# A change to a kernel

A Trainium2 kernel in Tile for eight cores. Each change is traced through the code before it is run; then its result is given, and at the end why.

## The inputs

From the reference program:

~~~python
D_MODEL = 1024
BATCH = 1
SEQ = 512
DEPTH = 2
HEAD_DIM = 64
N_SB_HEADS = 12
SB_WIDTH = N_SB_HEADS * HEAD_DIM
N_MEM_HEADS = 4
MEM_WIDTH = N_MEM_HEADS * HEAD_DIM
MEM_TOKENS = 256
MIX_WIDTH = SB_WIDTH + MEM_WIDTH
POOL_WINDOWS = (2, 4, 8, 16)
N_POOL_GROUPS = len(POOL_WINDOWS)
POOL_WIDTH = SB_WIDTH
POOL_GROUP = POOL_WIDTH // N_POOL_GROUPS
D_FF = -(-8 * D_MODEL // (3 * 256)) * 256
SB_BLOCK = 128
N_A_LAYERS = DEPTH // 2
N_B_LAYERS = DEPTH - N_A_LAYERS
EPS = 1e-6
kernel_name = "yoco_pool_stickbreak_hybrid"
_drawn_inputs = setup_float32
def setup_float32(seed: int = 0) -> dict:
    key = jax.random.key(0)
    ks = jax.random.split(key, 24)
    f32 = jnp.float32
    out_gain = (2.0 * DEPTH) ** -0.5
    def w(k, shape, fan_in, gain=1.0):
        return jax.random.normal(k, shape, f32) * (gain * fan_in ** -0.5)
    def g(k, shape):
        return 1.0 + 0.05 * jax.random.normal(k, shape, f32)
    na, nb = N_A_LAYERS, N_B_LAYERS
    return {
        "x": jax.random.normal(ks[0], (BATCH, SEQ, D_MODEL), f32),
        "mem": jax.random.normal(ks[1], (BATCH, MEM_TOKENS, D_MODEL), f32),
        "mem_norm": g(ks[2], (D_MODEL,)),
        "a_norm_mix": g(ks[3], (na, D_MODEL)),
        "a_w_in": w(ks[4], (na, D_MODEL, MIX_WIDTH), D_MODEL),
        "a_w_group": w(ks[5], (na, N_POOL_GROUPS, POOL_GROUP, POOL_GROUP), POOL_GROUP),
        "a_scale": g(ks[6], (na, POOL_WIDTH)),
        "a_w_mem_kv": w(ks[7], (na, D_MODEL, 2 * MEM_WIDTH), D_MODEL),
        "a_w_out": w(ks[8], (na, MIX_WIDTH, D_MODEL), MIX_WIDTH, out_gain),
        "a_norm_ffn": g(ks[9], (na, D_MODEL)),
        "a_w_gu": w(ks[10], (na, D_MODEL, 2 * D_FF), D_MODEL),
        "a_w_down": w(ks[11], (na, D_FF, D_MODEL), D_FF, out_gain),
        "kv_norm": g(ks[12], (D_MODEL,)),
        "w_kv": w(ks[13], (D_MODEL, 2 * SB_WIDTH), D_MODEL),
        "b_norm_mix": g(ks[14], (nb, D_MODEL)),
        "b_w_q": w(ks[15], (nb, D_MODEL, MIX_WIDTH), D_MODEL),
        "b_w_mem_kv": w(ks[16], (nb, D_MODEL, 2 * MEM_WIDTH), D_MODEL),
        "b_w_out": w(ks[17], (nb, MIX_WIDTH, D_MODEL), MIX_WIDTH, out_gain),
        "b_norm_ffn": g(ks[18], (nb, D_MODEL)),
        "b_w_gu": w(ks[19], (nb, D_MODEL, 2 * D_FF), D_MODEL),
        "b_w_down": w(ks[20], (nb, D_FF, D_MODEL), D_FF, out_gain),
        "final_norm": g(ks[21], (D_MODEL,)),
    }
def setup_float32(seed=0):
    import zlib
    import numpy as np
    out = dict(_drawn_inputs(seed))
    spreads = {}
    factors = {'mem_norm': 8.0,
     'a_norm_mix': 3.14,
     'a_scale': 2.838,
     'a_norm_ffn': 2.81,
     'kv_norm': 4.167,
     'b_norm_mix': 8.0,
     'b_norm_ffn': 3.206}
    for name, (base, spread) in spreads.items():
        noise = np.random.default_rng([zlib.crc32(name.encode()), seed]).standard_normal(out[name].shape)
        drawn = base * np.exp(spread * noise) if base else spread * noise
        out[name] = __import__('jax').numpy.asarray(drawn.astype(out[name].dtype))
    for name, factor in factors.items():
        out[name] = (out[name] * factor).astype(out[name].dtype)
    return out
def setup_inputs():
    return {k: jnp.asarray(v).astype(jnp.bfloat16) for k, v in setup_float32(0).items()}
~~~

## The kernel

This version passes the check below. Parts that the changes do not touch are left out, as marked.

~~~python
from contextlib import ExitStack
import numpy as np
import ml_dtypes
from concourse import mybir
import concourse.bass as bass
BF = mybir.dt.bfloat16
F32 = mybir.dt.float32
HF = mybir.dt.float16
ALU = mybir.AluOpType
ACT = mybir.ActivationFunctionType
AXL = mybir.AxisListType
ALL = [list(range(8))]
AX = ("core_a", "core_b", "hbm")
EPS = 1e-6
NEG = -30000.0
FT = (128, 128, 96)
def input_shard_spec():
    return {"a_w_down": (None, AX, None), "b_w_down": (None, AX, None)}
def _tables():
    bf = ml_dtypes.bfloat16
    common = np.zeros((128, 592), np.float32)
    i = np.arange(128)
# ... lines 23 to 49 left out
def kernel(tc, ins, outs):
# ... lines 51 to 55 left out
    V, S, PE, G = nc.vector, nc.scalar, nc.tensor, nc.gpsimd
    def after(dma, inst):
        if inst is not None:
            tc.add_manual_dep(
                dma.ins,
                inst.ins.name,
                mybir.DependencyInfo(mybir.DependencyClass.Sync, mybir.DependencyReason.DATA),
                reason="hold a load back",
            )
# ... lines 65 to 70 left out
    ):
# ... lines 72 to 76 left out
        com = wp.tile([128, 592], BF, name="com")
        ident, tri = com[:, 0:128], com[:, 128:256]
        nones, ones = com[:, 256:384], com[:, 384:512]
        selh, sel = com[:, 512:544], com[:, 544:592]
        vt = wp.tile([64, 128], BF, name="vt")
        V.memset(vt[:], 0.0)
        vecs = ["a_norm_ffn", "kv_norm", "b_norm_mix", "b_norm_ffn"]
        fgb = wp.tile([128, 16], BF, name="fgb")
        x = ins["x"][0]
        front = wp.tile([128, 8192], BF, name="front", tag="wq")
# ... lines 87 to 89 left out
        front2 = wp.tile([128, 8192], BF, name="front2", tag="wo")
# ... lines 91 to 94 left out
        wg = wp.tile([96, 2, 192], BF, name="wg")
        band = wp.tile([128, 400], BF, name="band")
        mask = wp.tile([128, 16], BF, name="mask")
# ... lines 98 to 109 left out
        for n, nm in enumerate(("mem_norm", "a_norm_mix")):
            ld2(out=fgb[:, 8 * n : 8 * n + 8], in_=row(nm).rearrange("(p k) -> p k", k=8))
        def load_mem_w(nm, o):
            src = pk(ins[f"{nm}_w_mem_kv"][0]).rearrange("p k (j n) -> p (k j) n", j=2)
            ld(out=wkvm[:, 4 * o : 4 * o + 8].rearrange("p k a n -> p (k a) n"), in_=src[:, :, bass.ds(grp * 64, 64)])
        def load_up(nm, parts):
            if nm not in gu:
                gu[nm] = wp.tile([128, 8, 2, 352], BF, name=f"gu{nm}")
            src = ins[f"{nm}_w_gu"][0].rearrange("(k p) (t n) -> p k t n", p=128, t=2)
            for t, k, n, deps in parts:
                dma = ld(out=gu[nm][:, k : k + n, t], in_=src[:, k : k + n, t, bass.ds(pid * 352, 352)])
                for inst in deps:
                    after(dma, inst)
# ... lines 123 to 135 left out
        for n, nm in enumerate(vecs):
# ... lines 137 to 142 left out
        def load_down(nm, dep):
            wd[nm] = wp.tile([128, 3, 1024], BF, name=f"wd{nm}")
            ds = ins[f"{nm}_w_down"][0]
            after(ld(out=wd[nm][:, 0:2, :], in_=ds[0:256, :].rearrange("(j p) n -> p j n", p=128)), dep)
            after(ld(out=wd[nm][0:96, 2, :], in_=ds[256:352, :]), dep)
        wkv = wp.tile([128, 8, 1536], BF, name="wkv")
        ld(out=wkv[:, 0, :], in_=ins["w_kv"][0:128, :])
        def load_rows(dst, src, k, n, dep=None):
            after(ld(out=dst[:, k : k + n, :], in_=kp(src)[:, k : k + n, :]), dep)
        ld(out=mask[:], in_=mask_d[bass.ds(pid, 1), :, :].rearrange("o p n -> (o p) n"))
        id16 = wp.tile([128, 128], HF, name="id16")
        G.tensor_copy(id16[:], ident)
        eps = wp.tile([128, 1], F32, name="eps")
        V.memset(eps[:], EPS)
        forty = wp.tile([128, 1], F32, name="forty")
        V.memset(forty[:], 40.0)
        fg = wp.tile([128, 16], F32, name="fg")
        V.tensor_copy(fg[:], fgb[:])
        bc = lambda a, shape: a.unsqueeze(len(a.shape)).to_broadcast(shape)
        stat = ap.tile([128, 5], F32, name="stat")
        rst = ap.tile([128, 5], F32, name="rst")
        xT = ap.tile([128, 8, 256], HF, name="xT", tag="drecv0")
        mT = ap.tile([128, 8, 256], HF, name="mT", tag="drecv1")
        hT = ap.tile([128, 8, 16], HF, name="hT")
        def rms_rows(src, rows, col):
            junk = tp.tile([128, 1024], BF, name="junk", bufs=1)
            S.activation(junk[0:rows], src, ACT.Square, accum_out=stat[0:rows, col : col + 1])
            rstd_rows(rows, col)
        def rstd_rows(rows, col):
            S.activation(rst[0:rows, col : col + 1], stat[0:rows, col : col + 1], ACT.Ln, bias=eps[0:rows], scale=1.0 / 1024)
            S.activation(rst[0:rows, col : col + 1], rst[0:rows, col : col + 1], ACT.Exp, scale=-0.5)
        def flip(src, rows):
            ps = pb.tile([128, 8, rows], BF, name="big")
            sv = src.rearrange("p (j k) -> p k j", k=8)
            for k in range(8):
                PE.transpose(ps[:, k, :], sv[:, k, :], ident[0:rows, 0:rows])
            return ps
# ... lines 180 to 182 left out
        def scaled(dst, ps, col, rows):
            V.tensor_tensor(dst, ps[:], bc(fg[:, col : col + 8], [128, 8, rows]), op=ALU.mult)
        zeros = front2[:, 4608:5120]
        V.memset(zeros, 0.0)
        def warm(n, cols=512, src=None):
            ps = pb.tile([128, 512], F32, name="big")
            src = com if src is None else src
            for _ in range(n):
                PE.matmul(ps[:, 0:cols], src[:, 0:128], src[:, 0:cols], start=True, stop=True)
# ... lines 192 to 198 left out
        kvs = ap.tile([128, 2, 128], HF, name="kvs")
        kTa = ap.tile([64, 256], HF, name="kTa")
        qT = ap.tile([64, 256], HF, name="qT")
        def mem_kv(dst, o, pool, nm, t):
            ps = pool.tile([128, 128], F32, name=nm)
            for k in range(8):
                PE.matmul(
                    ps[:], mT[:, k, 128 * t : 128 * t + 128], wkvm[:, 4 * o + k].rearrange("p a b -> p (a b)"),
                    start=k == 0, stop=k == 7,
                )
            S.activation(dst[:, t, :], ps[:], ACT.Copy, scale=rst[:, 2 + t : 3 + t])
        def project(src, rows, c0):
            ps = pb.tile([rows, 256], F32, name="big")
            for k in range(8):
                PE.matmul(ps[:, c0:256], src[:, k, :], win[:, k, c0:256], start=k == 0, stop=k == 7)
            return ps
        def projected(ps, rows, t, col, c0):
            u[t] = ap.tile([rows, 256], HF, name=f"u{t}")
            S.activation(u[t][:, c0:256], ps[:, c0:256], ACT.Copy, scale=rst[0:rows, col : col + 1])
        ps = project(xT[:, :, 0:128], 128, 0)
        junk = tp.tile([128, 1024], BF, name="junk2", bufs=1)
# ... lines 220 to 229 left out
        ps = project(xT[:, :, 128:256], 128, 0)
# ... lines 231 to 234 left out
        ps = psm.tile([64, 128], HF, name="sm")
# ... lines 236 to 238 left out
        ps = psm.tile([64, 128], HF, name="sm")
        PE.transpose(ps[:], u[1][:, 0:64], id16[:])
        V.tensor_copy(qT[:, 128:256], ps[:])
        ps = psm.tile([64, 256], HF, name="sm")
# ... lines 243 to 245 left out
        slab = ap.tile([128, 2, 256], HF, name="slab")
        prT = ap.tile([128, 2, 256], HF, name="prT")
        class Softmax:
            def __init__(self, ps, scale):
                self.ps, self.scale = ps, scale
                self.mx = tp.tile([128, 1], F32, name="mx")
                self.nb = tp.tile([128, 1], F32, name="nb")
                V.tensor_reduce(self.mx[:], ps, axis=AXL.X, op=ALU.max)
                V.tensor_scalar(self.nb[:], self.mx[:], -scale, None, op0=ALU.mult)
            def exp(self):
                self.sm = tp.tile([128, 1], F32, name="smx")
                self.e = tp.tile([128, 256], HF, name="esm")
                S.activation(self.e[:], self.ps, ACT.Exp, bias=self.nb[:], scale=self.scale, accum_out=self.sm[:])
            def div(self):
                rs = tp.tile([128, 1], F32, name="rsx")
                pn = tp.tile([128, 256], HF, name="pn")
                V.reciprocal(rs[:], self.sm[:])
                V.tensor_scalar(pn[:], self.e[:], rs[:], None, op0=ALU.mult)
                return pn
        soft = []
        for t in range(2):
            ps = pb.tile([128, 256], F32, name="big")
            PE.matmul(ps[:], qT[:, 128 * t : 128 * t + 128], kTa[:], start=True, stop=True)
            soft.append(Softmax(ps[:], 0.125))
        pT = ap.tile([96, 2, 256], HF, name="pooledT")
        soft[0].exp()
        for c in range(2):
            sl = slice(64 + 96 * c, 160 + 96 * c)
            ps = pb.tile([96, 256], F32, name="big")
# ... lines 275 to 282 left out
        vps = psm.tile([128, 64], BF, name="sm")
        PE.transpose(vps[:], vt[:], ident[0:64, 0:64])
        gains = wp.tile([128, 64], F32, name="gains")
        V.tensor_copy(gains[:], vps[:])
        gain = {n: gains[:, 8 * j : 8 * j + 8] for j, n in enumerate(vecs)}
        pns = [soft[t].div() for t in range(2)]
        for t, (d0, dn) in enumerate(((0, 128), (128, 64))):
            ps = pb.tile([dn, 256], F32, name="big")
# ... lines 291 to 293 left out
        for t in range(2):
            pt = psm.tile([128, 2, 128], HF, name="sm")
# ... lines 296 to 298 left out
        xsend = ap.tile([128, 2, 2, 512], HF, name="xsend", tag="dsend0")
        pss = [pb.tile([128, 512], F32, name="big") for _ in range(4)]
        def out_project(t, ns=range(4)):
            for n in ns:
                c, b = n // 2, n % 2
                PE.matmul(
                    pss[n][:], slab[:, t, 128 * b : 128 * b + 128], woa[:, t, 512 * c : 512 * c + 512], start=t == 0, stop=t == 1,
                )
        out_project(0, (0, 1))
        ps_mem = psm.tile([128, 256], F32, name="sm")
# ... lines 309 to 313 left out
        def evac_send(dst, ps, n):
            o = dst[:, n // 2, n % 2, :]
            if n % 2 == 0:
                return S.activation(o, ps, ACT.Copy)
            return V.tensor_copy(o, ps)
        last = []
        def exchange(out, n, sent, **how):
            cc = last[0]
            inc = cc.remote_dma_broadcast_einops(out, sent, remote_sem=cc.sems[n], **how)
            cc.wait_inc(cc.sems[n], inc, acquire=[out])
        def all_to_all(recv, send, stream):
            with tc.collective(replica_groups=ALL, shared_outs=[recv[:]], sems=2, stream=stream) as cc:
                incs = [
                    cc.remote_dma_broadcast_einops(
                        wide(recv, c), wide(send, c), remote_sem=cc.sems[c], rearrange="R (S p) f -> S (R p) f"
                    )
                    for c in range(2)
                ]
                for c in range(2):
                    cc.wait_inc(cc.sems[c], incs[c], acquire=[wide(recv, c)])
        for n in range(4):
            x_sent = evac_send(xsend, pss[n][:], n)
        all4 = lambda t: t.rearrange("p c b n -> p (c b n)")
        wide = lambda t, c: t[:, c].rearrange("p b n -> p (b n)")
        xrecv = ap.tile([128, 2, 2, 512], HF, name="xrecv")
        all_to_all(xrecv, xsend, "M")
        def split(xn, nm):
            hi = ap.tile([128, 256], BF, name=f"hi{nm}", tag=f"hi{nm[-1]}")
            lo = ap.tile([128, 256], HF, name=f"lo{nm}", tag=f"lo{nm[-1]}")
            xf = xn.rearrange("p a b -> p (a b)")
            V.tensor_copy(hi[:], xf)
            V.tensor_tensor(lo[:], xf, hi[:], op=ALU.subtract)
            return hi, lo
        class Norm:
            def __init__(self, s, ps_x, nm):
                self.s, self.nm, self.ps, self.xg = s, nm, ps_x, []
            def square(self):
                self.sq = tp.tile([128, 8, 32], BF, name="sq")
                S.activation(self.sq[:], self.ps[:], ACT.Square)
            def gained(self, g, raw):
                j = len(self.xg)
                if raw:
                    xg = tp.tile([128, 8, 32], HF, name=f"h{self.s}{j}{self.nm}", tag=f"h{self.s}{j}")
                else:
                    xg = tp.tile([128, 8, 32], F32, name=f"xg{j}{self.s}", bufs=1)
                marks[f"hk{self.s}"] = V.tensor_tensor(xg[:], self.ps[:], bc(gain[g], [128, 8, 32]), op=ALU.mult)
                self.xg.append(xg)
                return xg
            def keep(self):
                self.xn = tp.tile([128, 8, 32], F32, name=f"xn{self.s}", bufs=1)
                S.activation(self.xn[:], self.ps[:], ACT.Copy)
            def sums(self):
                self.pss = psm.tile([128, 32], F32, name="sm")
                for k in range(8):
                    PE.matmul(self.pss[:], ones, self.sq[:, k, :], start=k == 0, stop=k == 7)
            def rstd(self):
                self.r = tp.tile([128, 32], F32, name=f"r{self.s}")
                S.activation(self.r[:], self.pss[:], ACT.Ln, bias=eps[:], scale=1.0 / 1024)
                S.activation(self.r[:], self.r[:], ACT.Exp, scale=-0.5)
            def sums_rows(self):
                self.pss = psm.tile([32, 1], F32, name="sm")
                for k in range(8):
                    PE.matmul(self.pss[:], self.sq[:, k, :], ones[:, 0:1], start=k == 0, stop=k == 7)
            def rstd_rows(self):
                self.r = tp.tile([32, 1], F32, name=f"rr{self.s}")
                S.activation(self.r[:], self.pss[:], ACT.Ln, bias=eps[0:32], scale=1.0 / 1024)
                S.activation(self.r[:], self.r[:], ACT.Exp, scale=-0.5)
            def out(self):
                h = tp.tile([128, 8, 32], HF, name=f"h{self.s}0{self.nm}", tag=f"h{self.s}0")
                marks[f"h{self.nm}{self.s}"] = V.tensor_tensor(
                    h[:], self.xg[0][:], self.r.unsqueeze(1).to_broadcast([128, 8, 32]), op=ALU.mult
                )
                return h
            def parts(self):
                return split(self.xn, f"{self.nm}{self.s}")
        def proj(ps_out, w, kslice, rhs_of_k, first):
            for k in range(8):
                mm = PE.matmul(ps_out, w[:, k, kslice], rhs_of_k(k), start=first and k == 0, stop=k == 7, skip_group_check=True)
            return mm
        def gather_h(s, h, nm):
            dst = ap.tile([128, 8, 256], HF, name=f"hall{nm}{s}", tag=f"hall{s}")
            with tc.collective(replica_groups=ALL, shared_outs=[dst[:]], sems=1, stream=s) as cc:
                inc = cc.remote_dma_broadcast_einops(
                    dst[:], h.rearrange("p k t -> p (k t)"), remote_sem=cc.sems[0], repeat="R p f -> S p R f"
                )
                cc.wait_inc(cc.sems[0], inc, acquire=[dst[:]])
            return dst
        blocked = lambda a: a.rearrange("p (b r i) -> p r b i", b=2, i=16)
        owned = lambda a: a.rearrange("p (r b i) -> p r b i", b=2, i=16)
        def ffn_up(s, nm):
            actT = acts[s] = ap.tile([128, 3, 256], HF, name=f"actT{nm}{s}", tag=f"actT{s}")
            hv = hall[s].rearrange("p r (k t) -> p r k t", k=8)
            last = None
            for j, sz in enumerate(FT):
                ps = pb.tile([128, 2, 256], F32, name="big")
# ... lines 409 to 418 left out
                e = tp.tile([128, 256], F32, name=f"e{s}")
                g = tp.tile([128, 256], F32, name=f"g{s}", bufs=1)
# ... lines 421 to 426 left out
                gup = tp.tile([128, 256], F32, name=f"gup{s}")
# ... lines 428 to 432 left out
        def stage_u(s, nm="b"):
            actT = acts[s] = ap.tile([128, 3, 256], HF, name=f"actT{nm}{s}", tag=f"actT{s}")
            hv = hall[s].rearrange("p r (k t) -> p r k t", k=8)
            for j, sz in enumerate(FT):
                for t in range(2):
                    if j == 2:
                        ps = pb.tile([128, 256], F32, name="big")
                        gps[s, j, t] = ps[:]
                    elif t == 0:
                        ps = pb.tile([128, 2, 256], F32, name="big")
# ... lines 443 to 449 left out
        def stage_s(s, j):
            sz = FT[j]
            e = tp.tile([128, 256], F32, name=f"e{s}")
            g = tp.tile([128, 256], F32, name=f"g{s}", bufs=1)
# ... lines 454 to 459 left out
            gup = tp.tile([128, 256], F32, name=f"gup{s}")
# ... lines 461 to 464 left out
        def stage_d(s, nm="b"):
            for j in (0, 1, 2):
                sz = FT[j]
                for n in range(4):
                    c, b = n // 2, n % 2
                    if j == 0:
                        dps[s, n] = pb.tile([128, 512], F32, name="big")
# ... lines 472 to 477 left out
        def stage_dv(s, nm="b"):
            dsend = ap.tile([128, 2, 2, 512], HF, name=f"dsend{nm}{s}", tag=f"dsend{s}")
            if nm == "a":
                drecv[s] = ap.tile([128, 2, 2, 512], HF, name=f"drecv{nm}{s}", tag=f"drecv{s}")
            for n in range(4):
                marks[f"dsend{nm}{s}"] = evac_send(dsend, dps[s, n][:], n)
                a2a = "R (S p) f -> S (R p) f"
                if nm == "a" and n == 3:
                    all_to_all(drecv[s], dsend, s)
                elif nm == "b" and n % 2:
                    exchange(wide(drecv[s], n // 2), 2 * s + n // 2, wide(dsend, n // 2), rearrange=a2a)
                yield
        gps, dps = {}, {}
        def flat(t):
            return t.rearrange("p a b -> p (a b)")
        def fold(ps, recv, rows):
            for c in range(2):
                for b in range(2):
                    for k in range(4):
                        mm = PE.matmul(
                            ps[:, 4 * c + k, 16 * b : 16 * b + 16], recv[:, c, b, 128 * k : 128 * k + 128], rows,
                            start=False, stop=c == 1 and b == 1 and k == 3, skip_group_check=True,
                        )
            return mm
        marks, xres, hall, drecv, acts = {}, {}, {}, {}, {}
        def stage_a(s):
            ps = psm.tile([128, 8, 32], F32, name="sm")
# ... lines 505 to 526 left out
        for s in range(2):
            t_ = ap.tile([128, 6, 2, 2, 16], HF, name=f"qbd{s}")
            V.memset(t_[:], 0.0)
            qbd.append(t_)
            t_ = ap.tile([128, 2, 2, 32], HF, name=f"qmb{s}")
            V.memset(t_[:], 0.0)
            qmb.append(t_)
        kall, vall, oBs, norms = {}, {}, {}, {}
        def stage_c(s):
            ps = psm.tile([128, 8, 32], F32, name="sm")
            for n, t in enumerate(xres[s]):
                PE.matmul(flat(ps), id16[:] if n else ident, t[:], start=n == 0, stop=False, skip_group_check=True)
            marks[f"x2{s}"] = fold(ps, drecv[s], sel[:, 16:32])
            yield
            norms[f"B{s}"] = n = Norm(s, ps, "B")
            n.gained("kv_norm", True)
            yield
            n.square()
            yield
            n.sums()
            yield
            n.rstd()
            n.r3 = n.r.rearrange("p (b i) -> p b i", b=2).unsqueeze(1).to_broadcast([128, 6, 2, 16])
            yield
        def stage_k(s):
            n = norms[f"B{s}"]
            hk = n.xg[0]
            ps = psm.tile([128, 6, 32], F32, name="sm")
# ... lines 555 to 557 left out
            ks = ap.tile([128, 16, 2, 6], HF, name=f"ks{s}")
# ... lines 559 to 561 left out
            kall[s] = ap.tile([128, 8, 192], HF, name=f"kall{s}")
            with tc.collective(replica_groups=ALL, shared_outs=[kall[s][:]], sems=1, stream=s) as cc:
                inc = cc.remote_dma_broadcast_einops(
                    kall[s][:], ks.rearrange("p i b m -> p (i b m)"), remote_sem=cc.sems[0], repeat="R p f -> S p R f"
                )
                cc.wait_inc(cc.sems[0], inc, acquire=[kall[s][:]])
            yield
        def stage_cx(s):
            n = norms[f"B{s}"]
            n.gained("b_norm_mix", True)
            yield
            n.keep()
            yield
        def stage_parts(s, nm):
            xres[s] = norms[f"{nm}{s}"].parts()
            yield
        def stage_q(s):
            n = norms[f"B{s}"]
            hq = n.xg[1]
            ps = psm.tile([128, 6, 32], F32, name="sm")
# ... lines 582 to 591 left out
            ps = psm.tile([128, 2, 32], F32, name="sm")
            for m in range(6, 8):
                proj(ps[:, m - 6, :], wq, slice(128 * m, 128 * m + 128), lambda k: hq[:, k, :], True)
            yield
            for h in range(2):
                pp = slice(64 * h, 64 * h + 64)
                V.tensor_tensor(qmb[s][pp, :, h, :], ps[pp, :, :], n.r[pp].unsqueeze(1).to_broadcast([64, 2, 32]), op=ALU.mult)
            yield
        def stage_v(s):
            n = norms[f"B{s}"]
            hk = n.xg[0]
            ps = psm.tile([128, 6, 32], F32, name="sm")
            for m in range(6):
                proj(ps[:, m, :], wkv, slice(768 + 128 * m, 896 + 128 * m), lambda k: hk[:, k, :], True)
                if m == 2:
                    yield
            yield
            vT = tp.tile([128, 6, 32], HF, name=f"vT{s}")
            V.tensor_tensor(vT[:], ps[:], n.r.unsqueeze(1).to_broadcast([128, 6, 32]), op=ALU.mult)
            yield
            pv = psm.tile([32, 768], HF, name="sm")
            for m2 in range(6):
                PE.transpose(pv[:, 128 * m2 : 128 * m2 + 128], vT[:, m2, :], id16[:])
            yield
            vs = ap.tile([32, 768], HF, name=f"vs{s}")
            marks[f"vs{s}"] = V.tensor_copy(vs[:], pv[:])
            for b in range(2):
                vall[2 * s + b] = ap.tile([128, 768], HF, name=f"vall{2 * s + b}")
            with tc.collective(replica_groups=ALL, shared_outs=[vall[2 * s][:], vall[2 * s + 1][:]], sems=1, stream=s) as cc:
                inc = 0
                for b in range(2):
                    inc += cc.remote_dma_broadcast_einops(
                        vall[2 * s + b][:], vs[16 * b : 16 * b + 16, :], remote_sem=cc.sems[0], repeat="R p f -> S (R p) f"
                    )
                cc.wait_inc(cc.sems[0], inc, acquire=[vall[2 * s][:], vall[2 * s + 1][:]])
            yield
        def stage_m(s):
            oBs[s] = oB = ap.tile([128, 8, 32], HF, name=f"oB{s}")
            ps = psm.tile([128, 256], F32, name="sm")
            for pr in range(2):
                PE.matmul(
                    ps[64 * pr : 64 * pr + 64, :], qmb[s][:, pr].rearrange("p a b -> p (a b)"), kTB[:, pr, :], start=True, stop=True
                )
            yield
            sf = Softmax(ps[:], 0.125)
            yield
            sf.exp()
            yield
            pn = sf.div()
            yield
            pt = psm.tile([128, 2, 128], HF, name="sm")
            for j in range(2):
                PE.transpose(pt[:, j, :], pn[:, 128 * j : 128 * j + 128], id16[:])
            yield
            pmT = tp.tile([128, 2, 128], HF, name=f"pmT{s}")
            V.tensor_copy(pmT[:], pt[:])
            yield
            ps = psm.tile([128, 2, 64], F32, name="sm")
            for pr in range(2):
                for j in range(2):
                    PE.matmul(
                        ps[:, pr, :], vB[:, j, 2 * pr : 2 * pr + 2, :].rearrange("p a b -> p (a b)"), pmT[:, j, 64 * pr : 64 * pr + 64],
                        start=j == 0, stop=j == 1,
                    )
            yield
            for h in range(2):
                pp = slice(64 * h, 64 * h + 64)
                V.tensor_copy(oB[pp, 6:8, :], ps[pp, :, 32 * h : 32 * h + 32])
            yield
        f2 = lambda a: a.rearrange("p a b c -> p (a b c)")
        old = {"sp0": "junk", "sp1": "pooledT", "spb0": "prT", "spb1": "u0", "w0": "slab", "w1": "u1"}
        def room(s, kb, shape, dt, nm):
            if s == 0:
                pool = tp if nm == "sp" and kb == 0 else ap
                return pool.tile(shape, dt, name=f"{nm}{s}{kb}", tag=old[f"{nm}{kb}"], bufs=1)
            return tp.tile(shape, dt, name=f"{nm}{s}{kb}", bufs=1)
        zall, spall, spball, wall = ({}, {}), ({}, {}), ({}, {}), ({}, {})
        blocks = lambda s: list(reversed(range(2 * s + 2)))
        def stage_z(s, kb):
            nkb, zs, sps = 2 * s + 2, zall[s], spall[s]
            if True:
                b0 = 1 if kb == nkb - 1 else 0
                nb = 2 - b0
                z = pb.tile([128, 6, nb, 32], F32, name="big")
                kv4 = kall[kb // 2].rearrange("p r (i b m) -> p (r i) b m", m=6, b=2)
                for pr in range(6):
                    mm = PE.matmul(
                        z[:, pr].rearrange("p a b -> p (a b)"),
                        kv4[:, :, kb % 2, pr],
                        qbd[s][:, pr, b0:2].rearrange("p a b c -> p (a b c)"),
                        start=pr == 0, stop=True, skip_group_check=True,
                    )
                marks[f"z{s}{kb}"] = mm
                if kb >= 2 * s:
                    PE.matmul(
                        z[:, :, 0, :], ident, mexp.rearrange("p a b c -> p a (b c)"), start=False, stop=True, skip_group_check=True
                    )
                zs[kb] = z
                yield
                sp = room(s, kb, [128, 6, nb, 32], F32, "sp")
                S.activation(sp[:], z[:], ACT.Relu, bias=forty[:], scale=-1.0)
                S.activation(sp[:], sp[:], ACT.Exp, bias=forty[:], scale=-1.0)
                S.activation(sp[:], sp[:], ACT.Ln, bias=1.0)
                sps[kb] = sp
                yield
        def stage_x(s, kb):
            zs, sps, spbs = zall[s], spall[s], spball[s]
            if True:
                sp = sps[kb]
                spb = room(s, kb, list(zs[kb].shape), BF, "spb")
                V.tensor_tensor(sp[:], sp[:], zs[kb][:], op=ALU.max)
                yield
                V.tensor_copy(spb[:], sp[:])
                spbs[kb] = spb
                yield
# ... lines 707 to 723 left out
        def stage_P(s):
            order, nkb, ws = blocks(s), 2 * s + 2, wall[s]
            ops = psm.tile([128, 6, 2, 32], F32, name="sm")
# ... lines 727 to 748 left out
        def stage_e(s):
            ps = psm.tile([128, 8, 32], F32, name="sm")
# ... lines 751 to 765 left out
            if s == 1:
                yall = wp.tile([128, 2, 2, 1024], BF, name="yall", tag="wq")
                for q in range(2):
                    drecv[q] = ap.tile([128, 2, 2, 512], HF, name=f"drecvb{q}", tag=f"drecv{q}")
# ... lines 770 to 772 left out
                        tc.collective(replica_groups=ALL, shared_outs=[drecv[0][:], drecv[1][:], yall[:]], sems=9, stream="M")
# ... lines 774 to 776 left out
        def stage_ex(s):
            n = norms[f"C{s}"]
            n.gained("b_norm_ffn", False)
            yield
            n.keep()
            yield
        outp, ya = {}, {}
        stack = ExitStack()
        def stage_r(s):
            outp[s] = [pb.tile([32, 512], F32, name="big") for _ in range(2)]
            for c in range(2):
                for k in range(4):
                    for n, t in enumerate(xres[s]):
                        PE.matmul(
                            outp[s][c][:, 128 * k : 128 * k + 128], t.rearrange("p (k t) -> p k t", k=8)[:, 4 * c + k, :],
                            id16[:] if n else ident, start=k == 0 and n == 0, stop=False, skip_group_check=True,
                        )
                yield
        def stage_g(s):
            ps = outp[s]
            for c in range(2):
                for b in range(2):
                    PE.matmul(
                        ps[c][:], sel[:, 16 - 16 * b : 48 - 16 * b], drecv[s][:, c, b, :], start=False, stop=b == 1, skip_group_check=True
                    )
                yield
            ss = tp.tile([32, 2], F32, name=f"ss{s}", bufs=1)
            xg = tp.tile([32, 2, 512], HF, name=f"xo{s}", tag="junk2", bufs=1)
            for c in range(2):
                junk = tp.tile([128, 1024], BF, name="junk", bufs=1)
                S.activation(junk[0:32, 0:512], ps[c][:], ACT.Square, accum_out=ss[:, c : c + 1])
                yield
                if c == 0:
                    V.tensor_scalar(ss[:, 0:1], ss[:, 0:1], 1.0 / 1024, EPS, op0=ALU.mult, op1=ALU.add)
                V.tensor_tensor(xg[:, c], ps[c][:], fgain[:, 512 * c : 512 * c + 512], op=ALU.mult)
                yield
            r = tp.tile([32, 1], F32, name=f"ro{s}", bufs=1)
            S.activation(r[:], ss[:, 1:2], ACT.Ln, bias=ss[:, 0:1], scale=1.0 / 1024)
            S.activation(r[:], r[:], ACT.Exp, scale=-0.5)
            yield
            yo = ap.tile([32, 1024], BF, name=f"yo{s}", tag="yo")
            for c in range(2):
                V.tensor_scalar(yo[:, 512 * c : 512 * c + 512], xg[:, c], r[:], None, op0=ALU.mult)
            cc, inc = last[0], 0
            blocks = [(b, slice(0, 1024)) for b in range(2)]
            if s == 1:
                blocks = [(b, slice(512 * c, 512 * c + 512)) for c in range(2) for b in range(2)]
            for n, (b, cols) in enumerate(blocks):
                sem = cc.sems[5 + n if s else 4]
                got = cc.remote_dma_broadcast_einops(
                    ya[s][:, b, cols], yo[16 * b : 16 * b + 16, cols], remote_sem=sem, repeat="R p f -> S (R p) f"
                )
                inc += got
                if s == 1:
                    cc.wait_inc(sem, got, acquire=[ya[s][:, b, cols]])
            if s == 0:
                cc.wait_inc(cc.sems[4], inc, acquire=[ya[s]])
            for b, cols in blocks:
                kb = 2 * s + b
                ld(out=outs[0][0, 128 * kb : 128 * kb + 128, cols], in_=ya[s][:, b, cols])
            yield
        def chain(*gens):
            for g in gens:
                yield from g()
        runs = {}
        def go(seq):
            for nm in seq.split():
                if nm[0] == "w":
                    warm(int(nm[1:]))
                    continue
                if nm not in runs:
                    kind = nm.rstrip("0123456789")
                    st = [int(c) for c in nm[len(kind):]]
                    make = {
                        "a": stage_a, "c": stage_c, "cx": stage_cx, "q": stage_q, "v": stage_v, "m": stage_m, "z": stage_z,
                        "x": stage_x, "t": stage_t, "P": stage_P, "e": stage_e, "ex": stage_ex, "u": stage_u, "s": stage_s,
                        "d": stage_d, "k": stage_k, "ua": lambda s: stage_u(s, "a"), "sa": stage_s,
                        "da": lambda s: stage_d(s, "a"), "dva": lambda s: stage_dv(s, "a"), "dv": stage_dv, "g": stage_g, "r": stage_r,
                        "upa": lambda s: ffn_up(s, "a"),
                        "p": lambda s: stage_parts(s, "B"), "ep": lambda s: stage_parts(s, "C"),
                    }
                    runs[nm] = make[kind](*st)
                next(runs[nm])
        wq = wp.tile([128, 8, 1024], BF, name="wq", tag="wq")
        wob = wp.tile([128, 8, 1024], BF, name="wob", tag="wo")
# ... lines 862 to 868 left out
        mkvb = ap.tile([128, 1, 128], HF, name="mkvb")
# ... lines 870 to 873 left out
        mkv_all = ap.tile([128, 8, 128], HF, name="mkv_all")
        with tc.collective(replica_groups=ALL, shared_outs=[mkv_all[:]], sems=1, stream="M") as cc:
            inc = cc.remote_dma_broadcast_einops(
                mkv_all[:], mkvb.rearrange("p a b -> p (a b)"), remote_sem=cc.sems[0], repeat="R p f -> S p R f"
            )
            cc.wait_inc(cc.sems[0], inc, acquire=[mkv_all[:]])
        go("upa0 upa0")
        load_down("a", marks["hA1"])
        fgain = wp.tile([32, 1024], BF, name="fgain")
        after(ld(out=fgain[:], in_=row("final_norm")[0:1024].partition_broadcast(32)), marks["hA1"])
# ... lines 884 to 887 left out
        kTB = ap.tile([128, 2, 256], HF, name="kTB")
        kks = []
        mv = mkv_all.rearrange("p (g h) c -> p g h c", h=2)
        for pr in range(2):
            kk = tp.tile([128, 2, 2, 64], HF, name="kk")
            V.tensor_copy(kk.rearrange("p t g c -> p g t c"), mv[:, 2 * pr : 2 * pr + 2, :, 0:64])
            kks.append(kk)
        vB = ap.tile([128, 2, 4, 64], HF, name="vB")
        for t in range(2):
            V.tensor_copy(vB[:, t], mv[:, :, t, 64:128])
        mexp = ap.tile([128, 6, 2, 16], BF, name="mexp")
        V.tensor_copy(mexp.rearrange("p a b c -> p (a b) c"), mask.unsqueeze(1).to_broadcast([128, 12, 16]))
        go("upa0")
        ps = psm.tile([128, 2, 256], HF, name="sm")
# ... lines 902 to 904 left out
        V.tensor_copy(kTB[:], ps[:])
        go("upa0 ua1 upa0 da0 da0 da0 da0 da0 dva0 da0 dva0 da0 dva0 da0 dva0")
        for k in range(3, 8):
            load_rows(wq, ins["b_w_q"][0], k, 1, marks["dsenda0"])
        for k in range(3):
            load_rows(wob, ins["b_w_out"][0], k, 1, marks["dsenda0"])
        go("ua1 ua1 sa10 sa10 sa10 ua1 sa10 ua1 sa11 sa11 sa11 da1 sa12 ua1 sa12 sa11 c0 sa12 sa12 da1 c0 da1 cx0 da1 cx0 da1 p0 c0 da1 dva1 c0 dva1")
        go("da1 c0 da1 q0 dva1 dva1 k0 q0 q0 k0")
        for k in (3, 4):
            load_rows(wob, ins["b_w_out"][0], k, 1, marks["ks0"])
        go("v0 q0 c1 m0 v0 c1 m0 c1 z01 cx1 m0 z00")
        for k in (5, 6, 7):
            load_rows(wob, ins["b_w_out"][0], k, 1, marks["z00"])
        go("v0 k1 m0 z01 cx1 z00 x01 c1 p1 q1 c1 x01 x00 k1 t01 x00 m0 v0 q1 t00 t01 z10 m0 t01 v0 m0 v1 t00 z12 z10 m0 v1")
        go("t00 z11 x10 z12 z13 v1 P0 v1 P0 q1 x12 z13 v1")
        mid, late = [marks["ks1"], marks["vs0"]], [marks["vs1"]]
        load_up("b", [(t, k, 2, mid if t == 0 or k < 4 else late) for t in range(2) for k in (0, 2, 4, 6)])
        go("e0 x12 z11 x13 e0 q1 x13 x10 x11 t12 e0 m1 x11 t13 e0 ex0 t10 t12 e0 t13 t12 t11 e0")
        load_down("b", marks["hC0"])
        go("t13 t10 ex0 t10 t11 ep0 t11 m1 P1 m1 u0 P1 m1 u0 m1 u0 s00 m1 s00 s00 m1 u0 m1 s00 e1 s01 s01 s01 e1 u0 s01 e1")
        go("ex1 ex1 e1 d0 s02 e1 ep1 u0 s02 e1 d0 s02 d0 s02 d0 d0 d0 dv0 d0 dv0 d0 dv0 u1 dv0 u1 u1 s10 s10 s10 u1 s10 u1")
        go("s11 s11 s11 u1 s12 s12 s11 r0 s12 g0 r0 s12 g0 g0 g0 d1 g0 d1 g0 g0 d1 g0 d1 d1 d1 dv1 d1 dv1 d1 dv1 dv1 r1")
        go("r1 g1 g1 g1 g1 g1 g1 g1 g1")
        region.__exit__(None, None, None)
~~~

## The check

Each version is built for the chip and then run in the instruction-level simulator with its race detector on. The run must end, and the outputs must be finite and agree with the reference within bounds. A version can fail by a data race, a semaphore race, a deadlock, NaN or inf, wrong values, a read of memory that it has not written, or a refusal by the build. The simulator fills memory that was never written with NaN and refuses most reads of bytes that still belong to an earlier tile. Tile gives a tile its slot at its first write; tiles of one tag take their slots in the order in which the code first writes them, while other ready work may be reordered; a deadlock over slots is found when the kernel is built.

## Change 1, to the kernel above

~~~diff
--- before.py
+++ after.py
@@ -335,7 +335,7 @@
             x_sent = evac_send(xsend, pss[n][:], n)
         all4 = lambda t: t.rearrange("p c b n -> p (c b n)")
         wide = lambda t, c: t[:, c].rearrange("p b n -> p (b n)")
-        xrecv = ap.tile([128, 2, 2, 512], HF, name="xrecv")
+        xrecv = ap.tile([128, 2, 2, 512], HF, name="xrecv", tag="xrecv")
         all_to_all(xrecv, xsend, "M")
         def split(xn, nm):
             hi = ap.tile([128, 256], BF, name=f"hi{nm}", tag=f"hi{nm[-1]}")
@@ -352,24 +352,32 @@
                 S.activation(self.sq[:], self.ps[:], ACT.Square)
             def gained(self, g, raw):
                 j = len(self.xg)
-                if raw:
+                if raw and j == 0:
+                    xg = hkv[:, :, self.s, :]
+                elif raw:
                     xg = tp.tile([128, 8, 32], HF, name=f"h{self.s}{j}{self.nm}", tag=f"h{self.s}{j}")
                 else:
                     xg = tp.tile([128, 8, 32], F32, name=f"xg{j}{self.s}", bufs=1)
-                marks[f"hk{self.s}"] = V.tensor_tensor(xg[:], self.ps[:], bc(gain[g], [128, 8, 32]), op=ALU.mult)
+                marks[f"hk{self.s}"] = V.tensor_tensor(xg if raw and j == 0 else xg[:], self.ps[:], bc(gain[g], [128, 8, 32]), op=ALU.mult)
                 self.xg.append(xg)
                 return xg
             def keep(self):
                 self.xn = tp.tile([128, 8, 32], F32, name=f"xn{self.s}", bufs=1)
-                S.activation(self.xn[:], self.ps[:], ACT.Copy)
+                if self.nm == "A":
+                    V.tensor_copy(self.xn[:], self.ps[:])
+                else:
+                    S.activation(self.xn[:], self.ps[:], ACT.Copy)
             def sums(self):
                 self.pss = psm.tile([128, 32], F32, name="sm")
                 for k in range(8):
                     PE.matmul(self.pss[:], ones, self.sq[:, k, :], start=k == 0, stop=k == 7)
             def rstd(self):
-                self.r = tp.tile([128, 32], F32, name=f"r{self.s}")
-                S.activation(self.r[:], self.pss[:], ACT.Ln, bias=eps[:], scale=1.0 / 1024)
-                S.activation(self.r[:], self.r[:], ACT.Exp, scale=-0.5)
+                if self.nm == "B":
+                    self.r = rkv[:, self.s]
+                else:
+                    self.r = tp.tile([128, 32], F32, name=f"r{self.s}")[:]
+                S.activation(self.r, self.pss[:], ACT.Ln, bias=eps[:], scale=1.0 / 1024)
+                S.activation(self.r, self.r, ACT.Exp, scale=-0.5)
             def sums_rows(self):
                 self.pss = psm.tile([32, 1], F32, name="sm")
                 for k in range(8):
@@ -532,6 +540,8 @@
             V.memset(t_[:], 0.0)
             qmb.append(t_)
         kall, vall, oBs, norms = {}, {}, {}, {}
+        hkv = ap.tile([128, 8, 2, 32], HF, name="hkv")
+        rkv = ap.tile([128, 2, 32], F32, name="rkv")
         def stage_c(s):
             ps = psm.tile([128, 8, 32], F32, name="sm")
             for n, t in enumerate(xres[s]):
@@ -597,33 +607,32 @@
                 pp = slice(64 * h, 64 * h + 64)
                 V.tensor_tensor(qmb[s][pp, :, h, :], ps[pp, :, :], n.r[pp].unsqueeze(1).to_broadcast([64, 2, 32]), op=ALU.mult)
             yield
-        def stage_v(s):
-            n = norms[f"B{s}"]
-            hk = n.xg[0]
-            ps = psm.tile([128, 6, 32], F32, name="sm")
+        def stage_v():
+            ps = psm.tile([128, 6, 64], F32, name="sm")
             for m in range(6):
-                proj(ps[:, m, :], wkv, slice(768 + 128 * m, 896 + 128 * m), lambda k: hk[:, k, :], True)
+                proj(ps[:, m, :], wkv, slice(768 + 128 * m, 896 + 128 * m), lambda k: hkv[:, k].rearrange("p s t -> p (s t)"), True)
                 if m == 2:
                     yield
             yield
-            vT = tp.tile([128, 6, 32], HF, name=f"vT{s}")
-            V.tensor_tensor(vT[:], ps[:], n.r.unsqueeze(1).to_broadcast([128, 6, 32]), op=ALU.mult)
-            yield
-            pv = psm.tile([32, 768], HF, name="sm")
+            vT = tp.tile([128, 6, 64], HF, name="vT", bufs=1)
+            V.tensor_tensor(vT[:], ps[:], rkv.rearrange("p s t -> p (s t)").unsqueeze(1).to_broadcast([128, 6, 64]), op=ALU.mult)
+            yield
+            pv = psm.tile([64, 768], HF, name="sm")
             for m2 in range(6):
                 PE.transpose(pv[:, 128 * m2 : 128 * m2 + 128], vT[:, m2, :], id16[:])
             yield
-            vs = ap.tile([32, 768], HF, name=f"vs{s}")
-            marks[f"vs{s}"] = V.tensor_copy(vs[:], pv[:])
-            for b in range(2):
-                vall[2 * s + b] = ap.tile([128, 768], HF, name=f"vall{2 * s + b}")
-            with tc.collective(replica_groups=ALL, shared_outs=[vall[2 * s][:], vall[2 * s + 1][:]], sems=1, stream=s) as cc:
-                inc = 0
-                for b in range(2):
-                    inc += cc.remote_dma_broadcast_einops(
-                        vall[2 * s + b][:], vs[16 * b : 16 * b + 16, :], remote_sem=cc.sems[0], repeat="R p f -> S (R p) f"
-                    )
-                cc.wait_inc(cc.sems[0], inc, acquire=[vall[2 * s][:], vall[2 * s + 1][:]])
+            vs = ap.tile([64, 768], HF, name="vs")
+            marks["vs0"] = marks["vs1"] = V.tensor_copy(vs[:], pv[:])
+            for kb in range(4):
+                vall[kb] = ap.tile([128, 768], HF, name=f"vall{kb}")
+            with tc.collective(replica_groups=ALL, shared_outs=[vall[kb][:] for kb in range(4)], sems=2, stream="M") as cc:
+                for s in range(2):
+                    inc = 0
+                    for kb in (2 * s, 2 * s + 1):
+                        inc += cc.remote_dma_broadcast_einops(
+                            vall[kb][:], vs[16 * kb : 16 * kb + 16, :], remote_sem=cc.sems[s], repeat="R p f -> S (R p) f"
+                        )
+                    cc.wait_inc(cc.sems[s], inc, acquire=[vall[2 * s][:], vall[2 * s + 1][:]])
             yield
         def stage_m(s):
             oBs[s] = oB = ap.tile([128, 8, 32], HF, name=f"oB{s}")
@@ -689,8 +698,13 @@
                 zs[kb] = z
                 yield
                 sp = room(s, kb, [128, 6, nb, 32], F32, "sp")
-                S.activation(sp[:], z[:], ACT.Relu, bias=forty[:], scale=-1.0)
-                S.activation(sp[:], sp[:], ACT.Exp, bias=forty[:], scale=-1.0)
+                if (s, kb) in (((0, 0), (0, 1), )):
+                    S.activation(sp[:], z[:], ACT.Relu, bias=forty[:], scale=-1.0)
+                    S.activation(sp[:], sp[:], ACT.Exp, bias=forty[:], scale=-1.0)
+                else:
+                    V.tensor_scalar(sp[:], z[:], 40.0, None, op0=ALU.min)
+                    yield
+                    S.activation(sp[:], sp[:], ACT.Exp)
                 S.activation(sp[:], sp[:], ACT.Ln, bias=1.0)
                 sps[kb] = sp
                 yield
@@ -783,8 +797,14 @@
         outp, ya = {}, {}
         stack = ExitStack()
         def stage_r(s):
-            outp[s] = [pb.tile([32, 512], F32, name="big") for _ in range(2)]
+            if s == 1:
+                outp[s] = [pb.tile([32, 512], F32, name="big") for _ in range(2)]
+            else:
+                res0 = ap.tile([32, 2, 512], F32, name="res0", tag="xrecv")
+                outp[s] = [psm.tile([32, 512], F32, name="sm")]
             for c in range(2):
+                if c == 1 and s == 0:
+                    outp[s].append(psm.tile([32, 512], F32, name="sm"))
                 for k in range(4):
                     for n, t in enumerate(xres[s]):
                         PE.matmul(
@@ -792,14 +812,30 @@
                             id16[:] if n else ident, start=k == 0 and n == 0, stop=False, skip_group_check=True,
                         )
                 yield
+            if s == 0:
+                for c in range(2):
+                    S.activation(res0[:, c], outp[s][c][:], ACT.Copy)
+                    if c == 1:
+                        outp[s] = res0
+                    yield
         def stage_g(s):
-            ps = outp[s]
+            if s == 1:
+                ps = outp[s]
+            else:
+                ps = [pb.tile([32, 512], F32, name="big") for _ in range(2)]
             for c in range(2):
                 for b in range(2):
                     PE.matmul(
-                        ps[c][:], sel[:, 16 - 16 * b : 48 - 16 * b], drecv[s][:, c, b, :], start=False, stop=b == 1, skip_group_check=True
+                        ps[c][:], sel[:, 16 - 16 * b : 48 - 16 * b], drecv[s][:, c, b, :],
+                        start=s == 0 and b == 0, stop=b == 1, skip_group_check=True,
                     )
                 yield
+            if s == 0:
+                xs = ap.tile([32, 2, 512], F32, name="xs0", tag="dsend0")
+                for c in range(2):
+                    V.tensor_tensor(xs[:, c], ps[c][:], outp[s][:, c], op=ALU.add)
+                    yield
+                ps = [xs[:, c] for c in range(2)]
             ss = tp.tile([32, 2], F32, name=f"ss{s}", bufs=1)
             xg = tp.tile([32, 2, 512], HF, name=f"xo{s}", tag="junk2", bufs=1)
             for c in range(2):
@@ -908,21 +944,21 @@
             load_rows(wq, ins["b_w_q"][0], k, 1, marks["dsenda0"])
         for k in range(3):
             load_rows(wob, ins["b_w_out"][0], k, 1, marks["dsenda0"])
-        go("ua1 ua1 sa10 sa10 sa10 ua1 sa10 ua1 sa11 sa11 sa11 da1 sa12 ua1 sa12 sa11 c0 sa12 sa12 da1 c0 da1 cx0 da1 cx0 da1 p0 c0 da1 dva1 c0 dva1")
-        go("da1 c0 da1 q0 dva1 dva1 k0 q0 q0 k0")
+        go("ua1 ua1 sa10 sa10 sa10 ua1 sa10 c0 sa11 ua1 sa11 sa11 c0 cx0 k0 sa12 c0 cx0 sa11 sa12 p0 ua1 c0 sa12 da1 c0 sa12 da1 k0")
         for k in (3, 4):
             load_rows(wob, ins["b_w_out"][0], k, 1, marks["ks0"])
-        go("v0 q0 c1 m0 v0 c1 m0 c1 z01 cx1 m0 z00")
+        go("da1 q0 da1 q0 da1 da1 dva1 da1 dva1 da1 dva1 z00")
         for k in (5, 6, 7):
             load_rows(wob, ins["b_w_out"][0], k, 1, marks["z00"])
-        go("v0 k1 m0 z01 cx1 z00 x01 c1 p1 q1 c1 x01 x00 k1 t01 x00 m0 v0 q1 t00 t01 z10 m0 t01 v0 m0 v1 t00 z12 z10 m0 v1")
-        go("t00 z11 x10 z12 z13 v1 P0 v1 P0 q1 x12 z13 v1")
+        go("dva1 q0 z00 z01 q0 m0 m0 z01 x00 c1 x00 c1 m0 x01 v cx1 m0 c1 v cx1 x01 p1 c1 q1 c1 v t01 v q1 k1 t01 v")
+        go("t01 z10 k1")
         mid, late = [marks["ks1"], marks["vs0"]], [marks["vs1"]]
         load_up("b", [(t, k, 2, mid if t == 0 or k < 4 else late) for t in range(2) for k in (0, 2, 4, 6)])
-        go("e0 x12 z11 x13 e0 q1 x13 x10 x11 t12 e0 m1 x11 t13 e0 ex0 t10 t12 e0 t13 t12 t11 e0")
+        go("q1 z10 m0 t00 q1 z10 m0 z11 t00 m0 m1 z11 t00 x10 z11 P0 m0 z13 x10 z12 m1 P0 z13 m1 e0 z12 z13 m1 e0 x11 z12 x13")
+        go("x11 m1 x13 e0 x12 t13 e0 ex0 e0 x12 m1 ex0 t11 e0")
         load_down("b", marks["hC0"])
-        go("t13 t10 ex0 t10 t11 ep0 t11 m1 P1 m1 u0 P1 m1 u0 m1 u0 s00 m1 s00 s00 m1 u0 m1 s00 e1 s01 s01 s01 e1 u0 s01 e1")
-        go("ex1 ex1 e1 d0 s02 e1 ep1 u0 s02 e1 d0 s02 d0 s02 d0 d0 d0 dv0 d0 dv0 d0 dv0 u1 dv0 u1 u1 s10 s10 s10 u1 s10 u1")
-        go("s11 s11 s11 u1 s12 s12 s11 r0 s12 g0 r0 s12 g0 g0 g0 d1 g0 d1 g0 g0 d1 g0 d1 d1 d1 dv1 d1 dv1 d1 dv1 dv1 r1")
-        go("r1 g1 g1 g1 g1 g1 g1 g1 g1")
+        go("t13 t10 ep0 t13 t11 m1 t12 t10 t11 r0 m1 t10 t12 r0 r0 u0 t12 r0 P1 u0 P1 e1 s00 s00 s00 e1 u0 s00 e1 ex1 ex1 e1")
+        go("u0 e1 ep1 e1 u0 s01 s01 s01 u0 s02 s02 s01 d0 s02 u1 s02 u1 d0 s10 d0 s10 s10 d0 d0 d0 s10 dv0 d0 dv0 d0 dv0 u1")
+        go("dv0 u1 u1 s11 s11 s11 d1 s12 d1 s12 s11 u1 d1 s12 d1 s12 d1 d1 dv1 d1 dv1 d1 dv1 dv1 g0 g0 g0 r1 g0 g0 r1 g0")
+        go("g1 g0 g1 g0 g1 g0 g1 g1 g0 g1 g1 g1")
         region.__exit__(None, None, None)
~~~

### Trace

1. The hunks, in order.
 - `xrecv` gets `tag="xrecv"`.
 - `Norm.gained`: the first raw product goes to `hkv[:, :, self.s, :]`. `keep`: VectorE for "A". `rstd`: "B" writes `rkv[:, self.s]`, the rest an AP of a tile.
 - New `hkv` [128,8,2,32] HF and `rkv` [128,2,32] F32.
 - `stage_v` is one stage for both halves: PSUM [128,6,64], `pv` [64,768], `vs` [64,768], four `vall`, stream "M", `sems=2`.
 - `stage_z`: min on VectorE, then Exp, with one more yield, except for (0,0) and (0,1).
 - `stage_r(0)`: two "sm" banks, copied to `res0` (tag "xrecv"). `stage_g(0)`: fresh "big" banks, then `xs0` (tag "dsend0").
 - The `go` strings are reordered.

2. Trip counts. `c` has 5 yields, and c0 and c1 each appear five times. `v` has 5 and appears five times; name "v" gives `st=[]`, so `stage_v()` is legal. z00 and z01 take 2 and appear twice; z10 to z13 take 3 and appear three times each. x: 2 each. m0 and m1: 8 each. r0: 2+2=4, four entries. r1: 2. g0: 2+2+4+1+1=10, with 6 in the next-to-last string and 4 in the last. g1: 8. t: 3 each, e: 6, da1/d0/d1: 8, u: 6, all equal to the former counts. No generator runs out or stops short.

3. Does z00 read `qbd[0]` before q0 writes it? z00's first trip now follows only two q0 trips. The write is in left-out lines. The former string, which passes, ran q1 twice and then `z10`, which reads all of `qbd[1]` (`b0` is 0). So the write falls within the first two trips. `kall[0]` is set by the second k0, earlier. Closed.

4. `hkv`: who writes it before v? c0(2) writes half 0 and c1(2) half 1. The string reads `c1 x00 c1 m0 x01 v`, so both precede v(1). `rkv` half 1 is written at c1(5), which stands directly before v(3), the trip with `rkv.rearrange(...)`. q1(2) and k1 come after c1(5) too. k0(1) now precedes c0(5), and part of `stage_k` is left out. It has one hidden yield; whether `n.r` is used before that is not printed. The printed facts show no fault.

5. `stage_v` shapes. `hkv[:, k]` is [128,2,32], contiguous as 64. PSUM: 6·64·4 = 1536 bytes, one bank. Each m starts its own group with `start`; that clears bits, not data (the Trainium skill's PSUM page), and every m finishes before the next. `pv`: 768·2 = 1536 bytes, unit-step even-length transposes. Row of `vs` = 32s+16b+i, so `vs[16 * kb : 16 * kb + 16]` with kb=2s+b takes the right rows: kb=0 rows 0–15, kb=3 rows 48–63.

6. Semaphores of v: `sems[0]` counts kb 0 and 1, `sems[1]` kb 2 and 3; each wait covers its own sum. The s=0 sends are issued before the s=0 wait on every core, so none waits on an unsent message. The collective closes before `stage_e(1)` opens the last one on "M".

7. The min form: `relu(40 - z)` then `exp(40 - r)` is exp(min(z,40)), which is what the new pair computes. One PSUM input on VectorE is legal. The x stages start after the third z trip: x10 after z10(3), x13 after z13(3), x12 after z12(3).

8. t and P: t13(1) follows x13(2), t11(1) follows x11(2), x12(2) and x13(2); P1 follows t12(3), and P0 follows t00(3) and v(5). The inside of `stage_t` is left out. m0(8) precedes e0, as does P0(2).

9. FFN order. sa12(2) and s12(2) now precede the sixth u trip, which makes the up product of j=2. Could trip 2 read it? Those lines are partly left out. `gup` is created only after lines 454–459, and VectorE takes at most one PSUM tensor input (the PSUM page), so gate and up cannot both be read there by one instruction. The third trips follow u(6). Down: da1(1) follows sa10(4), da1(3) follows sa11(4), da1(5) follows sa12(4); d1 likewise.

10. "big" slots near d1: j=1's tile, (2,0), four `dps`, then (2,1). Can (2,1) be starved? j=1's tile goes at s11(3), which needs no `dps`. The pool size is left out, so no cycle is shown.

11. `stage_r(0)`. `xres[0]` is the "C" pair, since ep0 precedes. The first matmul clears the bank's bits, the other slices overwrite, and the lo part adds. No `stop` is ever set before the copy: does that matter? `last_mm` has no observable effect, and `skip_group_check=True` is given. The "sm" tiles: the first goes at r0(3), the second at r0(4); neither copy needs a later tile. `res0` is 2·512·4 = 4096 bytes, as is `xrecv`, whose readers belong to the earlier a stage.

12. `stage_g(0)`: `start=s == 0 and b == 0` covers the full 512 columns, b=1 adds, then `xs` = ps + `res0`. `xs0` takes 4096 bytes, the size of `dsend0`. The send reads that tile as an operand, so its release depends on it. g0 comes after all dv1 exchanges.

13. One slot, tag "junk2" with `bufs=1`: xo1 is first written at g1(4), in code before g0(10), which reads xo0 last. Is that a cycle? yo0 needs xo0 and `r`, from g0's own squares; none needs xo1. First-write order is xo0, xo1. Other ready work may be reordered, so yo0 goes ahead and frees the slot. "junk" is written and released by each Square alone. This closes on the scheduler's freedom.

14. "sm" slots in the v stretch: c1's tile goes at cx1(2), v's at v(3), which needs c1(5); c1's sums tile goes at c1(5). q1's tile, if late, holds up none of these. Space: +1024+256, minus one 1536-byte `vs`; `vT` does not grow.

15. Marks: `ks0`, `z00`, `ks1`, `vs0`, `vs1` and `hC0` are set in strings before their use.

16. Nothing printed leads to a failure. The riskiest new access is the xo1 write against the later-coded read of xo0. It is closed by `V.tensor_scalar(yo..., xg[:, c], r[:], ...)` depending only on s=0 data. Second is the early use of `n.xg[0]` in k0. The forecast is a pass.

Verdict before the run: it passes the check (chance of passing: 80 in 100).

### Result

The version deadlocked.

~~~text
concourse.bass_interp.DeadlockException: Deadlock detected!
Tile xo1_1939 (needed by I-1946, InstTensorTensor from kernel.py::847) is waiting for a slot of tag 'junk2' of pool 'tmp' (bufs=1); all of that tag's slots are held by xo0_1918.
If the tiles on a line above must be live at the same time, raise bufs= for their tag or give some of them another tag.
Core 0, ins I-1950, InstTensorScalarPtr from kernel.py::855 deadlocked waiting for instruction I-1946, InstTensorTensor from kernel.py::847 to start in instruction I-1950
Core 0, ins I-1951, InstTensorScalarPtr from kernel.py::855 deadlocked waiting for instruction I-1950, InstTensorScalarPtr from kernel.py::855 to start in instruction I-1951
Core 0, ins I-1952, InstRemoteDMABroadcastHostgenTriggerAnt from kernel.py::862 deadlocked waiting for instruction I-1951, InstTensorScalarPtr from kernel.py::855 to complete in instruction I-1952
Core 0, ins I-1952, InstRemoteDMABroadcastHostgenTriggerAnt from kernel.py::862 deadlocked waiting for instruction I-1950, InstTensorScalarPtr from kernel.py::855 to complete in instruction I-1952
Core 0, ins I-1953, InstRemoteDMABroadcastHostgenTriggerAnt from kernel.py::862 deadlocked waiting for instruction I-1952, InstRemoteDMABroadcastHostgenTriggerAnt from kernel.py::862 to start in instruction I-1953
Core 0, ins I-1954, InstRemoteWaitInc from kernel.py::869 deadlocked waiting for instruction I-1953, InstRemoteDMABroadcastHostgenTriggerAnt from kernel.py::862 to complete in instruction I-1954
Core 0, ins I-1954, InstRemoteWaitInc from kernel.py::869 deadlocked waiting for instruction I-1952, InstRem
~~~

## Trying a fix

Step 13 found this wait but closed it wrongly. The last string runs g1(4) before g0(10). `xo1_1939` is first written by I-1946, queued on VectorE ahead of I-1950 and I-1951, the `yo0` writes that last read `xo0_1918`. I-1950 waits for I-1946 to start, and I-1946 waits for the one 'junk2' slot, which only those reads release. The actual order kept I-1946 ahead although I-1950 needs only s=0 data. I-1952 to I-1954, the `yo0` sends and their wait, merely follow; the message is cut after them. The changed last `go` string set this off, since formerly g0 ended before g1 began. A repair can put g0(10) before g1(4). Moving one entry does so without another buffer, whose space cannot be checked here. `junk` and `yo` have no such crossing.

~~~diff
--- before.py
+++ after.py
@@ -961,4 +961,4 @@
         go("u0 e1 ep1 e1 u0 s01 s01 s01 u0 s02 s02 s01 d0 s02 u1 s02 u1 d0 s10 d0 s10 s10 d0 d0 d0 s10 dv0 d0 dv0 d0 dv0 u1")
         go("dv0 u1 u1 s11 s11 s11 d1 s12 d1 s12 s11 u1 d1 s12 d1 s12 d1 d1 dv1 d1 dv1 d1 dv1 dv1 g0 g0 g0 r1 g0 g0 r1 g0")
-        go("g1 g0 g1 g0 g1 g0 g1 g1 g0 g1 g1 g1")
+        go("g1 g0 g1 g0 g1 g0 g0 g1 g1 g1 g1 g1")
         region.__exit__(None, None, None)
~~~

The string still holds four g0 and eight g1 entries, so every trip count stands. Now g0(9), g0(10), then g1(4): both reads of `xo0` precede the first write of `xo1` on VectorE. `r` of g0 waits only for g1(3)'s Square on ScalarE, which needs no `xo1`. No space is added. The remaining risk is a race or wrong values that the deadlock hid, above all in the merged `v` exchange or the reused `xrecv` and `dsend0` slots. Chance of passing: 86 in 100.

The patched version passed the check.

The run confirms that moving g0(10) ahead of g1(4) cures the fault, though the patched version was not run on a chip. It gives up only the chance for g1(4) and g1(5) to come before g0's tail; a tag of its own for each `xo` tile was untested. The forecast's "waits only for g1(3)'s Square" is false: `r` also reads `ss`, which g0's own Squares fill.

## Why change 1 failed

A tag with `bufs=1` gives its slot to the second tile only after the last read of the first, so that read must not stand behind the second tile's first write in one engine's order. The slot rule and the start-order edge come from the message; that VectorE's order made the edge is likely. The earlier kernel had the same tag, but all eight g0 trips preceded the first g1.

On a chip. The build stops while the instructions are being ordered, so no program exists and nothing reaches a chip.

The trace in hindsight. Step 13 found the place and closed it wrongly: "Other ready work may be reordered, so yo0 goes ahead and frees the slot." It tested only data dependence and took permission to reorder as a promise that the scheduler would move the reads of xo0 ahead of a blocked VectorE instruction. No printed line gives that promise, and step 16 rested the verdict on it.

Step 2's own counts, six g0 trips and then four, place xo1's first write at entry seven of the last string and xo0's last reads at entry nine, both on VectorE. With `bufs=1` that order was visible before the run as a risk. The patched version moves the reads to entry seven and the write to entry eight, and passes.

To carry over. When reordered stage trips interleave two users of a `bufs=1` tag, find the trip that first writes the second tile and the trip that last reads the first; if the write comes earlier in code on the same engine, do not count on the scheduler to move the read ahead.
